# A change to a kernel

A Trainium2 kernel in raw Bass. Each change is traced through the code before it is run; then its result is given, and at the end why.

## The inputs

From the reference program:

~~~python
D_MODEL = 2048
BATCH = 1
SEQ = 256
DEPTH = 1
CTX_LEN = 256
GRID_W = 64
GLA_HEADS = 4
GLA_V_WIDTH = D_MODEL // 2
GLA_K_WIDTH = GLA_V_WIDTH // 2
GLA_HEAD_K = GLA_K_WIDTH // GLA_HEADS
GLA_HEAD_V = GLA_V_WIDTH // GLA_HEADS
GLA_GATE_RANK = 16
GLA_GATE_TEMP = 16.0
GLA_CHUNK = 64
HY_WIDTH = D_MODEL // 2
HY_EMB_DIM = 33
HY_FILTER_HIDDEN = 64
HY_N_INNER = 2
HY_FAST_DECAY = 0.3
HY_SLOW_DECAY = 1.5
HY_DECAY_TARGET = 1e-2
FFN_HIDDEN = ((8 * D_MODEL // 3 + 255) // 256) * 256
NORM_EPS = 1e-6
IN_SIZES = (GLA_K_WIDTH, GLA_K_WIDTH, GLA_V_WIDTH, GLA_GATE_RANK, GLA_GATE_RANK,
            GLA_V_WIDTH, 3 * HY_WIDTH, 2 * D_MODEL)
IN_WIDTH = sum(IN_SIZES)
IN_OFFSETS = tuple(sum(IN_SIZES[:i + 1]) for i in range(len(IN_SIZES) - 1))
CTX_COL_START = IN_SIZES[0]
CTX_COL_END = sum(IN_SIZES[:5])
kernel_name = "hybrid_gla_hyena_dit_layer"
~~~

The reference program's inputs, by name, type and shape:

~~~text
x: float32 [1, 256, 2048]
c: float32 [1, 2048]
ctx: float32 [1, 256, 2048]
c_ctx: float32 [2048]
w_ada: float32 [1, 2048, 12288]
b_ada: float32 [1, 12288]
norm_pre_mix: float32 [1, 2048]
norm_post_mix: float32 [1, 2048]
norm_pre_ffn: float32 [1, 2048]
norm_post_ffn: float32 [1, 2048]
w_in: float32 [1, 2048, 10272]
gla_wg_f: float32 [1, 16, 512]
gla_bg_f: float32 [1, 512]
gla_wg_b: float32 [1, 16, 512]
gla_bg_b: float32 [1, 512]
gla_norm: float32 [1, 256]
hy_short_w: float32 [1, 3, 3072]
hy_short_b: float32 [1, 3072]
hy_emb_w: float32 [1, 33, 64]
hy_emb_b: float32 [1, 64]
hy_mlp_w: float32 [1, 2, 64, 64]
hy_mlp_b: float32 [1, 2, 64]
hy_freq: float32 [1, 3, 64]
hy_out_w: float32 [1, 64, 2048]
hy_skip: float32 [1, 1024]
p_gla: float32 [1, 1024, 2048]
p_hy: float32 [1, 1024, 2048]
w_out: float32 [1, 2048, 2048]
ffn_gate: float32 [1, 2048, 5632]
ffn_up: float32 [1, 2048, 5632]
ffn_down: float32 [1, 5632, 2048]
~~~

## The kernel

This version passes the check below. Parts that the changes do not touch are left out, as marked.

~~~python
import math
from contextlib import ExitStack
import numpy as np
import concourse.bass as bass
from concourse import mybir
D, SEQ, CTX = 2048, 256, 256
HEADS, DK, DV, RANK = 4, 128, 256, 16
KW_, VW_ = HEADS * DK, HEADS * DV
CHUNK, TEMP = 64, 16.0
HY, EMB, HID = 1024, 33, 64
FFN = 5632
EPS = 1e-6
P = 128
KD = D // P
C_Q, C_K, C_V, C_LR = 0, KW_, 2 * KW_, 2 * KW_ + VW_
C_G = C_LR + 2 * RANK
C_ZH = C_G + VW_
C_MG = C_ZH + 3 * HY
K_ID, K_ONE, K_TRI, K_TRC, K_REL, K_FWD = 0, 128, 256, 640, 896, 1408
K_END = K_FWD + 1024
def layer(nc, x, c, ctxt, c_ctx, w_ada, b_ada, n_pre_mix, n_post_mix, n_pre_ffn, n_post_ffn, w_in,
# ... lines 22 to 25 left out
    ALU, ACT = mybir.AluOpType, mybir.ActivationFunctionType
    MUL, ADD, SUB = ALU.mult, ALU.add, ALU.subtract
    es = ExitStack()
    with es:
# ... lines 30 to 36 stand in the diff
        ARENA = O_EVC + 2048
        es.enter_context(nc.sbuf_tensor("arena", [P, ARENA], u8))
# ... lines 39 to 54 stand in the diff
        filt_f = at("filt_f", O_HX + 24 * KB, [P, HY])
        filt_b = at("filt_b", O_HX + 28 * KB, [P, HY])
        toks = at("toks", O_M + 16 * KB, [P, 4, D])
        outw = at("outw", O_ACC, [HID, D])
        modrow = at("modrow", O_A2, [2, D])
        junk = at("junk", O_GB, [P, D])
        hdn = at("hdn", O_RAW, [HID, 2, 256])
        hdt = at("hdt", O_RAW + 2 * KB, [HID, 4, 256])
        ztile = at("ztile", O_RAW + 6 * KB, [EMB, 256])
        embw = at("embw", O_RAW + 7 * KB, [EMB, HID])
        mlpw = at("mlpw", O_RAW + 7 * KB + 256, [HID, 2, HID])
        vrow1 = at("vrow1", O_RAW + 8 * KB, [P, P])
        vrow2 = at("vrow2", O_RAW + 8 * KB + 512, [112, P])
        evt = at("evt", O_GB, [P, 2, 512])
        wgz = at("wgz", O_GB + 4 * KB, [33, 1024])
# ... lines 70 to 74 left out
        lr = at("lr", O_M + 32 * KB, [33, 512])
# ... lines 76 to 91 left out
        em = at("em", O_GB, [P, 2, 2, P])
# ... lines 93 to 104 left out
        mer = at("mer", O_HX, [P, KD, 512], f32r)
# ... lines 106 to 113 left out
        hx2 = at("hx2", O_HX, [P, KD, 512], f32r)
# ... lines 115 to 117 left out
        yo = at("yo", O_HX, [P, 2, D])
        junk2 = at("junk2", O_M, [P, 2, D])
# ... lines 120 to 122 left out
        modc = at("modc", O_COL + 960, [P, 6, KD])
        cs = at("cs", O_COL + 1344, [P, 2, KD])
# ... lines 125 to 137 left out
        def bank(b, n=1):
            return ps[:, 512 * b:512 * (b + n)]
# ... lines 140 to 142 left out
        s_const = sem("s_const")
        s_vec = sem("s_vec")
        s_zero = sem("s_zero")
        s_pick = sem("s_pick")
        s_toks = sem("s_toks")
        s_win = sem("s_win")
        ada_in = [sem(f"ada_in{i}") for i in range(4)]
        ada_mm, ada_sum = sem("ada_mm"), sem("ada_sum")
# ... lines 151 to 157 stand in the diff
        a2_in = [sem(f"a2_in{i}") for i in range(2)]
        a2_done = sem("a2_done")
        s_wgz, s_kks, s_kkl, s_inv = sem("s_wgz"), sem("s_kks"), sem("s_kkl"), sem("s_inv")
        s_row = [sem(f"s_row{i}") for i in range(4)]
        s_x1 = sem("s_x1")
        j_act, j_dve, j_pe = sem("j_act"), sem("j_dve"), sem("j_pe")
        j_sum, j_xn, w_sq = sem("j_sum"), sem("j_xn"), sem("w_sq")
        n_pe, n_act, n_dve = sem("n_pe"), sem("n_act"), sem("n_dve")
        f_act, f_add, f_up = sem("f_act"), sem("f_add"), sem("f_up")
        f_silu, f_dve = sem("f_silu"), sem("f_dve")
        hs_hi, hs_lo = sem("hs_hi"), sem("hs_lo")
        e_act, e_dve = sem("e_act"), sem("e_dve")
        y_done = sem("y_done")
        y_sq, y_row = sem("y_sq"), sem("y_row")
        s_out = sem("s_out")
        c_act, c_dve, c_pe = sem("c_act"), sem("c_dve"), sem("c_pe")
        GROUPS = ([("lr", 0, 4), ("kv", 0, 8), ("kv", 1, 8), ("kv", 2, 8)]
# ... lines 175 to 178 left out
        UNITS = [(n, kind, i, q, q == cnt - 1) for n, (kind, i, cnt) in enumerate(GROUPS)
                 for q in range(cnt)]
        NM = len(UNITS)
        NG = FFN // 256
        NF = 8 * NG
# ... lines 184 to 187 left out
        def banks_of(n):
            kind, i, _ = GROUPS[n]
            if kind == "lr":
                return 4
            if kind in ("kv", "p", "w"):
                return 4 * (i % 2)
            return 4 + 2 * (n % 2)
# ... lines 195 to 211 left out
        def upto(table, engine, n):
            return sum(engine in s[3] for s in table[:n + 1])
# ... lines 214 to 220 left out
        A2_CHUNK = [3, 4, 2, 5]
        A2_AT = ([a for a in range(32)] + [37 + int(1.7 * a) for a in range(32)]
                 + [97 + int(1.7 * a) for a in range(32)] + [162 + int(1.9 * a) for a in range(32)])
        def a2_at(u):
            return [a for a, v in enumerate(A2_AT) if v == u]
        START = [("turn", 0, -9, "pda"), ("turn", 1, 3, "pd")]
# ... lines 227 to 242 left out
        def unit_source(u):
            n, kind, i, q, last = UNITS[u]
            w3 = w_in.rearrange("(k p) n -> p k n", p=P)
            if kind == "lr":
# ... lines 247 to 249 left out
            if kind in ("q", "g", "zh", "mg"):
                c0 = {"q": C_Q, "g": C_G, "zh": C_ZH, "mg": C_MG}[kind] + 256 * i
                return w3[:, 4 * q:4 * q + 4, c0:c0 + 256], 4
# ... lines 253 to 257 left out
        def _(sp):
            for v, r0, nr in ((c, 0, 16), (c_ctx, 16, 16)):
                sp.dma_start(vrow1[r0:r0 + nr, :], v.rearrange("a (r n) -> (a r) n", n=P)
                             ).then_inc(s_vec1, 16)
            sp.dma_start(cp[:, K_ID:K_ONE + P], k_pack[:, K_ID:K_ONE + P]).then_inc(s_id, 16)
            for v, r0, nr in ((b_ada[:, 0:2 * D], 32, 32), (b_ada[:, 3 * D:5 * D], 64, 32),
                              (n_pre_mix, 96, 16), (n_pre_ffn, 112, 16)):
                sp.dma_start(vrow1[r0:r0 + nr, :], v.rearrange("a (r n) -> (a r) n", n=P)
                             ).then_inc(s_vec1, 16)
            ada = w_ada.rearrange("(k p) n -> p k n", p=P)
            for n in range(N_ADA):
                if n == 4:
                    for j, t in enumerate((x, ctxt)):
                        sp.dma_start(toks[:, 2 * j:2 * j + 2, :],
                                     t.rearrange("(t p) n -> p t n", p=P)).then_inc(s_toks, 16)
                if n >= 4:
                    ada_done(sp, n - 4)
                sp.dma_start(ada_raw[:, n % 4, :], ada[:, n % KD, D * (n // KD):D * (n // KD + 1)]
                             ).then_inc(ada_in[n % 4], 16)
            sp.wait_ge(t_sem["p"], upto(START, "p", startno("filt", 1)))
# ... lines 278 to 318 stand in the diff
                    sp.dma_start(out[P * t:P * (t + 1), 1024 * hh:1024 * (hh + 1)],
                                 yo[:, t, 1024 * hh:1024 * (hh + 1)]).then_inc(s_out, 16)
            sp.wait_ge(s_out, 64)
        @block.gpsimd
        def _(pool):
            pool.dma_start(outw[:], out_w).then_inc(s_win, 16)
            pool.dma_start(win[:], k_win.rearrange("(t p) n -> p t n", p=P)).then_inc(s_win, 16)
            pool.wait_ge(s_zero, 3)
# ... lines 327 to 345 stand in the diff
            pool.dma_start(acc[:], n_post_ffn.broadcast_to([P, D])).then_inc(s_row[3], 16)
        @block.scalar
        def _(act):
# ... lines 349 to 364 left out
            def start_step(n):
                name, i, _, order = START[n]
                enter_step(act, "a", START, t_sem, n)
                done = t_sem["a"]
                if name == "turn":
                    nc.scalar.activation(cs[:].rearrange("p a k -> p (a k)"), col1[:, 0:2 * KD],
# ... lines 371 to 373 left out
                elif name == "rows":
                    if i:
                        act.wait_ge(t_sem["p"], upto(START, "p", startno("cols")))
                    nc.scalar.activation(modrow[:], ps[0:2, 0:D], ACT.Copy).then_inc(done, 1)
                elif name == "spec":
                    nc.scalar.activation(kk[:, i].rearrange("p a n -> p (a n)"), bank(4, 4),
                                         ACT.Copy).then_inc(done, 1)
                elif name == "square":
# ... lines 382 to 385 left out
                    nc.scalar.activation(st[:, 4:8], st[:, 0:4], ACT.Sqrt, bias=eps[:, 0:1],
                                         scale=1.0 / D).then_inc(done, 1)
            for n in start_at(-9):
                if "a" in START[n][3]:
                    start_step(n)
            for n in range(N_ADA + 1):
                for s in start_at(n):
# ... lines 393 to 403 stand in the diff
                if j == 0:
                    act.wait_ge(t_sem["d"], upto(START, "d", len(START) - 1))
                if j >= 2:
# ... lines 407 to 417 left out
            def evac(n):
                kind, i, cnt = GROUPS[n]
                b = banks_of(n)
                act.wait_ge(mm_done, last_unit(n) + 1)
                if kind == "lr":
                    nc.scalar.activation(evc[0:32], halves(b, 1)[0:32], ACT.Copy).then_inc(ev_act, 1)
                elif kind == "kv":
                    act.wait_ge(t_sem["d"], upto(START, "d", len(START) - 1))
                    dst = kl[:] if i == 0 else vl[:, :, 512 * (i - 1):512 * i]
                    nc.scalar.activation(dst, bank(b, 2).rearrange("p (t n) -> p t n", t=2),
                                         ACT.Copy).then_inc(ev_act, 1)
# ... lines 429 to 436 left out
                else:
                    act.wait_ge(ev_dve, n)
                    if kind == "p":
                        nc.scalar.activation(evh[:], halves(b + 2, 1), ACT.Copy)
                    nc.scalar.activation(evc[:], halves(b, 1), ACT.Copy).then_inc(ev_act, 1)
# ... lines 442 to 446 left out
            def step(n):
# ... lines 448 to 458 left out
                elif name == "ctxs":
                    nc.scalar.activation(s0[:].rearrange("p a n -> p (a n)"), bank(0, 4), ACT.Copy
                                         ).then_inc(done, 1)
                elif name == "kturn":
                    nc.scalar.activation(kt[:].rearrange("p a n -> p (a n)"), bank(0, 2), ACT.Copy
# ... lines 464 to 470 left out
                elif name == "mix":
                    nc.scalar.activation(ot[:, 2 * i:2 * i + 2, :],
                                         bank(0).rearrange("p (e n) -> p e n", e=2), ACT.Copy)
# ... lines 474 to 479 left out
                elif name == "uturn":
                    nc.scalar.activation(ut[:].rearrange("p a n -> p (a n)"), bank(0, 4), ACT.Copy
                                         ).then_inc(done, 1)
            for uu in range(NM):
# ... lines 484 to 486 left out
                if done >= 0 and UNITS[done][4]:
                    evac(UNITS[done][0])
                if done >= 2 and UNITS[done - 2][4] and UNITS[done - 2][1] == "mg":
                    gates(UNITS[done - 2][0])
                for n in steps_at(done):
# ... lines 492 to 500 stand in the diff
            nc.scalar.activation(st[:, 18:20], st[:, 16:18], ACT.Sqrt, bias=eps[:, 0:1],
                                 scale=1.0 / D).then_inc(j_act, 1)
            for t in range(2):
# ... lines 504 to 506 left out
                if t == 0:
                    for uu in (NM, NM + 1):
                        first_high(uu)
            act.wait_ge(j_act, 3)
            nc.scalar.activation(st[:, 24:26], st[:, 22:24], ACT.Sqrt, bias=eps[:, 0:1],
                                 scale=1.0 / D).then_inc(j_act, 1)
            for uu in (NM + 2, NM + 3):
                first_high(uu)
            for j in range(KD):
                act.wait_ge(n_pe, j + 1)
                if j >= 2:
                    act.wait_ge(n_dve, j - 1)
                nc.scalar.activation(evt2[:, j % 2, :], bank(4 + j % 4)[:, 0:256], ACT.Identity,
                                     bias=modc[:, 5, j:j + 1], scale=modc[:, 4, j:j + 1]
                                     ).then_inc(n_act, 1)
# ... lines 522 to 531 stand in the diff
                    if j in (10, 18):
                        k = (j - 10) // 8
                        act.wait_ge(mm_done, it * 16 + (NM + 8 * k + 8))
                        act.wait_ge(f_dve, it * 2 + (k + 1))
                        nc.scalar.activation(ft[:, 0].rearrange("p (t n) -> p t n", t=2),
                                             halves(4 * k, 1), ACT.Copy)
                        nc.scalar.activation(ft[:, 1].rearrange("p (t n) -> p t n", t=2),
                                             halves(4 * k + 2, 1), ACT.Copy).then_inc(f_act, 1)
# ... lines 540 to 543 left out
            def hidden_high(kt_i, slot, it=None):
                if kt_i >= 4:
                    if it is None:
                        act.wait_ge(mm_done, NM + NF + 2 * (kt_i - 3))
                    else:
                        act.wait_ge(mm_done, it * 8 + (NM + NF + 2 * (kt_i - 3)))
                src = hf[:, kt_i, :] if it is None else \
                    hf[:, bass.ds(it * 4 + kt_i, 1), :].rearrange("p a n -> p (a n)")
                nc.scalar.activation(hs[:, slot, 0:256], src, ACT.Copy).then_inc(hs_hi, 1)
# ... lines 553 to 555 left out
            for j in range(4, 8):
                if j % 2 == 0:
                    hidden_high(j // 2, j // 2)
                high_at(NM + NF, j, j % 4)
            with act.Fori(0, (FFN // P - 4) // 4) as it:
                for j in range(8, 16):
                    if j % 2 == 0:
                        hidden_high(j // 2, j // 2 % 4, it)
                    high_at(NM + NF, j, j % 4, it, 8)
# ... lines 565 to 569 left out
            nc.scalar.activation(st[:, 30:32], st[:, 28:30], ACT.Sqrt, bias=eps[:, 0:1],
                                 scale=1.0 / D).then_inc(e_act, 1)
        @block.vector
        def _(dve):
# ... lines 574 to 583 left out
            def start_step(n):
                name, i, _, order = START[n]
                enter_step(dve, "d", START, t_sem, n)
                done = t_sem["d"]
# ... lines 588 to 608 left out
                elif name == "filt":
# ... lines 610 to 616 left out
                    V.tensor_tensor(filt_o[:, i, :], filt_f[:], filt_b[:], SUB).then_inc(done, 1)
                elif name == "cols":
                    for k in range(2):
                        m = bank(4)[:, 0:2 * KD].rearrange("p (j k) -> p k j", k=2)[:, k, :]
                        if i == 0:
                            ins = V.tensor_tensor(modc[:, 2 + k, :], m,
                                                  col1[:, B_SH1:B_SH1 + KD], ADD)
                        else:
                            link(V.tensor_tensor(modc[:, k, :], m, col1[:, B_SC1:B_SC1 + KD], ADD))
                            ins = V.scalar_tensor_tensor(modc[:, k, :], modc[:, k, :], 1.0,
                                                         col1[:, N_MIX:N_MIX + KD], ADD, MUL)
# ... lines 628 to 635 left out
            for n in start_at(-9):
                if "d" in START[n][3]:
                    start_step(n)
            for n in range(N_ADA + 1):
                if n < N_ADA:
                    dve.wait_ge(ada_in[n % 4], 16 * (n // 4 + 1))
                    if n == 0:
                        dve.wait_ge(t_sem["a"], 1)
                    for v in range(2):
                        d, w = dacc[:, n // KD, v, :], ada_raw[:, n % 4, ADA_PE:]
                        col = cs[:, v, n % KD:n % KD + 1]
                        if n % KD == 0:
                            V.tensor_scalar(d, w, col, None, MUL).then_inc(ada_sum, 1)
                        else:
                            dve.wait_ge(ada_sum, 2 * n + v - 1)
                            V.scalar_tensor_tensor(d, w, col, d, MUL, ADD).then_inc(ada_sum, 1)
# ... lines 652 to 663 stand in the diff
                        unit_low(uu)
                dve.wait_ge(m_act, j + 1)
                if j == 0:
                    dve.wait_ge(t_sem["p"], upto(START, "p", len(START) - 1))
                e = evt[:, j % 2, :].rearrange("p (s n) -> p s n", s=2)
                link(V.tensor_copy(hxc[:, :, j, 0:256], e))
                V.tensor_tensor(hxc[:, :, j, 256:512], e, hxc[:, :, j, 0:256].bitcast(f32), SUB
                                ).then_inc(m_dve, 1)
            V.memset(lr[32:33, :], 1.0)
            def evac(n):
                kind, i, cnt = GROUPS[n]
                b = banks_of(n)
                dve.wait_ge(ev_act, n + 1)
                if kind == "lr":
                    V.tensor_tensor(lr[0:32, :].rearrange("p (t n) -> p t n", t=2),
                                    halves(b, 0)[0:32], evc[0:32], ADD).then_inc(ev_dve, 1)
                elif kind == "kv":
                    dst = kc[:] if i == 0 else vc[:, :, 512 * (i - 1):512 * i]
                    V.tensor_copy(dst, bank(b + 2, 2).rearrange("p (t n) -> p t n", t=2)
# ... lines 683 to 687 left out
                elif kind in ("g", "mg"):
                    if kind == "g":
                        dve.wait_ge(x_sem["p"], upto(STEPS, "p", stepno("ctxs")))
                    dst = (g if kind == "g" else mg)[:, 2 * i:2 * i + 2]
                    V.tensor_tensor(dst, halves(b, 0), evc[:], ADD).then_inc(ev_dve, 1)
                elif kind == "zh":
                    link(V.tensor_tensor(evc[:], halves(b, 0), evc[:], ADD))
                    part, tile0 = i // 4, 2 * (i % 4)
                    dst = (x0[:, tile0:tile0 + 2], u_[:, tile0:tile0 + 2], zc[:])[part]
                    taps = lambda k, j: col2[:, SH_W + 24 * k + j:SH_W + 24 * k + j + 1]
                    for t in range(2):
                        j = 2 * i + t
                        ins = V.tensor_scalar(dst[:, t], evc[:, t], taps(1, j),
# ... lines 701 to 725 left out
            def gated(i):
                dve.wait_ge(mm_done, last_unit(N_GRP["w"][i]) + 1)
                if i == 0:
                    dve.wait_ge(x_sem["d"], upto(STEPS, "d", stepno("row")))
# ... lines 730 to 734 left out
            def a2(a):
                r = a % 32
                dve.wait_ge(a2_in[a % 2], 16 * (a // 2 + 1))
                src, dst = a2raw[:, a % 2, :], acc[:, 1024 * (r % 2):1024 * (r % 2 + 1)]
                if r < 2:
                    if a == 0:
                        dve.wait_ge(t_sem["p"], upto(START, "p", len(START) - 1))
                    elif 32 <= a < 96:
                        dve.wait_ge(x_sem["p"], upto(STEPS, "p", stepno("red", a // 32 - 1)))
                    elif a >= 96:
                        dve.wait_ge(x_sem["d"], upto(STEPS, "d", stepno("row")))
                    V.tensor_scalar(dst, src, cs[:, 0, 0:1], None, MUL).then_inc(a2_done, 1)
                else:
                    dve.wait_ge(a2_done, a - 1)
                    V.scalar_tensor_tensor(dst, src, cs[:, 0, r // 2:r // 2 + 1], dst, MUL, ADD
                                           ).then_inc(a2_done, 1)
            def step(n):
# ... lines 752 to 757 left out
                elif name == "red" and i == 1:
                    link(V.tensor_tensor(modc[:, 4, :], bank(0)[:, 0:KD], col1[:, B_SC2:B_SC2 + KD],
                                         ADD))
                    V.scalar_tensor_tensor(modc[:, 4, :], modc[:, 4, :], 1.0,
                                           col1[:, N_FFN:N_FFN + KD], ADD, MUL).then_inc(done, 1)
# ... lines 763 to 768 left out
                elif name == "decay":
                    dst = lac if i else la
# ... lines 771 to 795 left out
                elif name == "score":
# ... lines 797 to 807 left out
                    for d in range(2):
                        for t in range(2):
                            c0 = 1536 + 256 * d + P * t
# ... lines 811 to 814 left out
                elif name == "onorm":
# ... lines 816 to 819 left out
                    elif i == 2:
                        dve.wait_ge(done, upto(STEPS, "d", n - 1))
                        for e in range(2):
                            ins = V.tensor_tensor(o4[:, :, e, :], o4[:, :, e, :], ssq[:], MUL)
                    else:
                        dve.wait_ge(done, upto(STEPS, "d", n - 1))
# ... lines 826 to 830 left out
                elif name == "dft":
                    dve.wait_ge(s_kkl, 16)
                    f, half = i // 2, slice(512 * (i % 2), 512 * (i % 2) + 512)
# ... lines 834 to 850 left out
                elif name == "cut":
                    src, dst = ((ot, ohl), (yhy, yhl))[i]
                    link(V.tensor_copy(dst[:, :, 0:256], src[:]))
                    V.tensor_tensor(dst[:, :, 256:512], src[:], dst[:, :, 0:256].bitcast(f32), SUB
                                    ).then_inc(done, 1)
            for uu in range(NM):
                if uu not in EARLY:
                    unit_low(uu)
                for a in a2_at(uu):
                    a2(a)
                done = uu - LAG
                if done >= 0 and UNITS[done][4]:
                    if UNITS[done][1] == "w":
                        gated(UNITS[done][2])
                    else:
                        evac(UNITS[done][0])
# ... lines 867 to 887 left out
                    ins = V.tensor_scalar(xn[:, t, cols], x1[:, t, cols], st[:, 26 + t:27 + t],
                                          None, MUL)
                ins.then_inc(j_xn, 1)
# ... lines 891 to 897 stand in the diff
                link(V.tensor_copy(hx2[:, j, 0:256], evt2[:, j % 2, :]))
                V.tensor_tensor(hx2[:, j, 256:512], evt2[:, j % 2, :],
                                hx2[:, j, 0:256].bitcast(f32), SUB).then_inc(n_dve, 1)
# ... lines 901 to 912 stand in the diff
                        V.tensor_tensor(ft[:, 2].rearrange("p (t n) -> p t n", t=2),
                                        halves(4 * k, 0),
                                        ft[:, 0].rearrange("p (t n) -> p t n", t=2), ADD
# ... lines 916 to 928 left out
            def hidden_low(kt_i, slot, it=None):
                dve.wait_ge(hs_hi, (kt_i + 1) if it is None else it * 4 + (kt_i + 1))
                src = hf[:, kt_i, :] if it is None else \
                    hf[:, bass.ds(it * 4 + kt_i, 1), :].rearrange("p a n -> p (a n)")
                V.tensor_tensor(hs[:, slot, 256:512], src, hs[:, slot, 0:256].bitcast(f32), SUB
                                ).then_inc(hs_lo, 1)
            for k in range(2):
                hidden_low(k, k)
# ... lines 937 to 948 stand in the diff
            dve.wait_ge(e_act, 1)
            link(V.reciprocal(st[:, 32:34], st[:, 30:32]))
            dve.wait_ge(y_row, 2)
# ... lines 952 to 957 left out
        def _(pe):
            mm, turn = nc.tensor.matmul, nc.tensor.transpose
            def start_step(n):
                name, i, _, order = START[n]
                enter_step(pe, "p", START, t_sem, n)
                done = t_sem["p"]
# ... lines 964 to 971 left out
                elif name == "sine":
                    w, v = (embw[:], ztile[:]) if i == 0 else (mlpw[:, i - 1, :], hdn[:, (i - 1) % 2, :])
                    mm(ps[0:HID, 2048:2304], w, v, start=True, stop=True).then_inc(done, 1)
                elif name == "filt":
                    if i == 0:
                        pe.wait_ge(s_win, 32)
                    for k in range(4):
                        ins = mm(bank(4 + k), hdn[:, 0, P * i:P * (i + 1)],
                                 outw[:, 512 * k:512 * (k + 1)], start=True, stop=True)
                    ins.then_inc(done, 1)
                elif name == "spec":
                    for k, src in enumerate((filt_e, filt_o)):
                        for half in range(2):
                            for t in range(2):
                                ins = mm(bank(4 + 2 * k + half),
# ... lines 987 to 990 left out
                elif name == "rows":
                    pe.wait_ge(ada_sum, 2 * KD * (i + 1))
                    pe.wait_ge(s_pick, 3)
                    for c0, c1 in ((ADA_PE, 1536), (1536, D)):
                        for v in range(2):
                            ins = mm(ps[0:2, c0:c1], pick[:, v:v + 2],
                                     dacc[:, i, v, c0 - ADA_PE:c1 - ADA_PE], start=(v == 0),
                                     stop=(v == 1))
                    ins.then_inc(done, 1)
                elif name == "cols":
                    for j in range(KD):
# ... lines 1002 to 1004 left out
            for n in start_at(-9):
                if "p" in START[n][3]:
                    start_step(n)
            pe.wait_ge(t_sem["a"], 1)
            for n in range(N_ADA + 1):
                if n < N_ADA:
                    pe.wait_ge(ada_in[n % 4], 16 * (n // 4 + 1))
                    if n == KD:
                        pe.wait_ge(t_sem["a"], upto(START, "a", startno("rows")))
                    k = n % KD
                    for c0, c1 in ((0, 512), (512, 1024), (1024, ADA_PE)):
                        ins = mm(ps[0:2, c0:c1], cs[:, :, k], ada_raw[:, n % 4, c0:c1],
                                 start=(k == 0), stop=(k == KD - 1))
                    ins.then_inc(ada_mm, 1)
                for s in start_at(n):
                    if "p" in START[s][3]:
                        start_step(s)
            pe.wait_ge(t_sem["d"], upto(START, "d", len(START) - 1))
            def turn_tokens(j):
                if j >= 4:
                    pe.wait_ge(m_act, j - 3)
                for t in range(4):
# ... lines 1027 to 1045 stand in the diff
                        pe.wait_ge(ev_act, n - 1)
                    if kind == "p" and i == 0:
                        for e in "pda":
                            if e != "p":
                                pe.wait_ge(x_sem[e], upto(STEPS, e, len(STEPS) - 1))
                    if kind == "kv" and i == 0:
                        pe.wait_ge(m_dve, KD)
                pe.wait_ge(lo_done, uu + 1)
                if kind == "lr":
                    for kq in range(4):
# ... lines 1056 to 1089 stand in the diff
                name, i, _, order = STEPS[n]
                enter_step(pe, "p", STEPS, x_sem, n)
                done = x_sem["p"]
                if name == "red":
                    pe.wait_ge(a2_done, 32 * (i + 1))
# ... lines 1095 to 1097 left out
                    if i < 2:
                        for j in range(KD):
                            ins = mm(bank(0)[:, j:j + 1], acc[:, P * j:P * (j + 1)], ones[:, 0:1],
                                     start=True, stop=True)
                    else:
                        for q in range(4):
                            ins = mm(bank(q), ones, acc[:, 512 * q:512 * (q + 1)], start=True,
                                     stop=True)
                elif name == "decay":
                    if i:
                        pe.wait_ge(s_wgz, 64)
                    for t in range(2):
                        for d in range(2):
                            ins = mm(bank(2 * t + d), lr[:, 256 * i + P * t:256 * i + P * (t + 1)],
                                     wgz[:, 512 * d:512 * (d + 1)], start=True, stop=True)
                elif name == "ctxw":
                    for d in range(2):
                        for t in range(2):
                            far = 1 - t if (t == 0) == (d == 0) else None
                            cols = slice(512 * d, 512 * (d + 1))
                            ins = mm(bank(2 * d + t), tri[d], lac[:, t, cols], start=True,
                                     stop=far is None)
                            if far is not None:
                                ins = mm(bank(2 * d + t), tri[2], lac[:, far, cols], start=False,
# ... lines 1122 to 1141 left out
                elif name == "cum":
                    if i:
                        head_squares()
                    for d in range(2):
                        for t in range(2):
                            c0 = 512 * d + 256 * t
# ... lines 1148 to 1150 left out
                elif name == "score":
                    for half in (1, 0):
# ... lines 1153 to 1161 left out
                        for d in range(2 if half else 0):
                            for t in range(2):
                                c0 = 1536 + 256 * d + P * t
# ... lines 1165 to 1168 left out
                elif name == "mix":
                    for e in range(2):
# ... lines 1171 to 1175 left out
                        for d in range(2):
                            for ch in range(4):
# ... lines 1178 to 1180 left out
                                c0 = 256 * e + 64 * ch
# ... lines 1182 to 1192 left out
                elif name == "dft":
                    f, half = i // 2, i % 2
                    for ri in range(2):
                        for t in range(2):
                            ins = mm(bank(ri), fwd[:, t, 256 * ri + P * f:256 * ri + P * (f + 1)],
                                     ut[:, t, 512 * half:512 * (half + 1)], start=(t == 0),
                                     stop=(t == 1))
                elif name == "idft":
                    pe.wait_ge(s_inv, 16)
                    for k in range(4):
                        ch = 4 * i + k
                        for m in range(4):
                            ins = mm(ps[:, 256 * k:256 * (k + 1)],
# ... lines 1206 to 1208 left out
            def head_squares():
                for e in range(2):
                    ins = mm(bank(3)[:, 0:SEQ], ones, o2[:, e, :], start=(e == 0), stop=(e == 1))
                return ins
            for j in range(KD):
# ... lines 1214 to 1217 left out
            for uu in range(NM):
# ... lines 1219 to 1223 left out
            pe.wait_ge(a2_done, 128)
            pe.wait_ge(ev_act, N_GRP["w"][0] + 1)
            pe.wait_ge(j_dve, 2)
            for q in range(4):
                ins = mm(bank(q), ones, acc[:, 512 * q:512 * (q + 1)], start=True, stop=True)
            ins.then_inc(j_pe, 1)
            def ffn_unit(j, it=None):
                k, up, q = j // 8, j // 4 % 2, j % 4
                if j % 8 == 0:
                    pe.wait_ge(f_up, k + 1 if it is None else it * 2 + (k + 3))
                pe.wait_ge(lo_done, NM + j + 1 if it is None else it * 16 + (NM + 16 + j + 1))
                for kq in range(4):
# ... lines 1236 to 1242 stand in the diff
                if j % 8 == 0:
                    pe.wait_ge(j_xn, j // 8 + 1)
                if j == 0:
                    pe.wait_ge(j_dve, 4)
# ... lines 1247 to 1257 left out
            pe.wait_ge(n_act, KD)
# ... lines 1259 to 1263 left out
            def down(kts, it=None):
                for kt_i in kts:
                    off = 0 if it is None else it
                    pe.wait_ge(hs_lo, (kt_i + 1) if it is None else it * 4 + (kt_i + 1))
                    for half in range(2):
                        uu = NM + NF + 2 * kt_i + half
                        pe.wait_ge(lo_done, (uu + 1) if it is None else it * 8 + (uu + 1))
# ... lines 1271 to 1277 stand in the diff
            down(range(4))
            with pe.Fori(0, FFN // P // 4 - 2) as it:
                down(range(4, 8), it)
            down(range(FFN // P - 4, FFN // P - 1))
            kt_i = FFN // P - 1
            pe.wait_ge(hs_lo, kt_i + 1)
            pe.wait_ge(lo_done, NM + NF + 2 * kt_i + 2)
            for t in range(2):
# ... lines 1286 to 1292 stand in the diff
    f = np.float32
    j, i = np.meshgrid(np.arange(P), np.arange(P), indexing="ij")
    same = j // CHUNK == i // CHUNK
# ... lines 1296 to 1326 left out
_INS = ["x", "c", "ctx", "c_ctx", "w_ada", "b_ada", "norm_pre_mix", "norm_post_mix", "norm_pre_ffn",
        "norm_post_ffn", "w_in", "gla_wg_f", "gla_bg_f", "gla_wg_b", "gla_bg_b", "gla_norm",
# ... lines 1329 to 1356 left out
~~~

## The check

Each version is built for the chip and then run in the instruction-level simulator with its race detector on. The run must end, and the outputs must be finite and agree with the reference within bounds. A version can fail by a data race, a semaphore race, a deadlock, NaN or inf, wrong values, a read of memory that it has not written, or a refusal by the build. The simulator fills memory that was never written with NaN and refuses most reads of bytes that still belong to an earlier tile.

## Change 1, to the kernel above

~~~diff
--- before.py
+++ after.py
@@ -30,7 +30,7 @@
         def sem(name):
             return es.enter_context(nc.semaphore(name))
         KB = 1024
-        O_RAW, O_HI, O_LO, O_A2, O_ACC, O_GB = 0, 16 * KB, 32 * KB, 48 * KB, 56 * KB, 64 * KB
+        O_RAW, O_HI, O_A2, O_ACC, O_GB = 0, 32 * KB, 48 * KB, 56 * KB, 64 * KB
         O_HX, O_RC, O_M, O_C = 72 * KB, 104 * KB, 136 * KB, 192 * KB
         O_COL = O_C + K_END * 4
         O_EVC = O_COL + 1728
@@ -39,16 +39,17 @@
         BASE = nc.sbuf_base - ARENA
         def at(name, off, shape, dt=f32):
             return nc.alloc_sbuf_tensor_at(name, shape, dt, offset=BASE + off)
-        raw = at("raw", O_RAW, [P, 4, 1024])
+        RING = 8
+        raw = at("raw", O_RAW, [P, RING, 1024])
+        lo = at("lo", O_RAW, [P, RING, 1024], f32r)
         hi = at("hi", O_HI, [P, 4, 1024], f32r)
-        lo = at("lo", O_LO, [P, 4, 1024], f32r)
         a2raw = at("a2raw", O_A2, [P, 2, 1024])
         acc = at("acc", O_ACC, [P, D])
         grow = at("grow", O_GB, [P, D])
         hxc = at("hxc", O_HX, [P, 2, KD, 512], f32r)
         hx, hc = hxc[:, 0], hxc[:, 1]
         ada_raw = at("ada_raw", O_RC, [P, 4, D])
-        dacc = at("dacc", O_HI, [P, 2, 2, 768])
+        dacc = at("dacc", O_RAW + 16 * KB, [P, 2, 2, 768])
         filt_e = at("filt_e", O_HX, [P, 2, HY])
         filt_o = at("filt_o", O_HX + 8 * KB, [P, 2, HY])
         win = at("win", O_HX + 16 * KB, [P, 2, HY])
@@ -151,7 +152,7 @@
         s_id, s_vec1 = sem("s_id"), sem("s_vec1")
         t_sem = {e: sem(f"start_{e}") for e in "pda"}
         m_pe, m_act, m_dve = sem("m_pe"), sem("m_act"), sem("m_dve")
-        w_in_s = [sem(f"w_in{i}") for i in range(4)]
+        w_in_s = [sem(f"w_in{i}") for i in range(RING)]
         hi_done, lo_done, mm_done = sem("hi_done"), sem("lo_done"), sem("mm_done")
         ev_act, ev_dve, gate_done = sem("ev_act"), sem("ev_dve"), sem("gate_done")
         x_sem = {e: sem(f"step_{e}") for e in "pda"}
@@ -278,41 +279,29 @@
             sp.wait_ge(t_sem["d"], upto(START, "d", startno("filt", 1)))
             sp.wait_ge(t_sem["a"], upto(START, "a", startno("filt", 1)))
             for uu in range(NM):
-                if uu >= 4:
-                    sp.wait_ge(hi_done, uu - 3)
-                    sp.wait_ge(lo_done, uu - 3)
+                if uu >= RING:
+                    sp.wait_ge(mm_done, uu - RING + 1)
                 srcw, kt_n = unit_source(uu)
                 width = srcw.shape[1] * srcw.shape[2]
-                dst = raw[:, uu % 4, 0:width].rearrange("p (k n) -> p k n", k=kt_n)
-                sp.dma_start(dst, srcw).then_inc(w_in_s[uu % 4], 16)
-                for a in (a2_at(uu - 2) if uu < NM - 1 else a2_at(uu - 2) + a2_at(uu - 1)):
-                    if a == 0:
-                        sp.wait_ge(t_sem["p"], upto(START, "p", len(START) - 1))
-                    if a >= 2:
-                        sp.wait_ge(a2_done, a - 1)
-                    r = a % 32
-                    c0 = D * A2_CHUNK[a // 32] + 1024 * (r % 2)
-                    sp.dma_start(a2raw[:, a % 2, :], ada[:, r // 2, c0:c0 + 1024]
-                                 ).then_inc(a2_in[a % 2], 16)
+                dst = raw[:, uu % RING, 0:width].rearrange("p (k n) -> p k n", k=kt_n)
+                sp.dma_start(dst, srcw).then_inc(w_in_s[uu % RING], 16)
             gate3 = w_gate.rearrange("(k p) n -> p k n", p=P)
             up3 = w_up.rearrange("(k p) n -> p k n", p=P)
             with sp.Fori(0, NG // 2) as it:
                 for j in range(16):
                     w3 = (gate3, up3)[j // 4 % 2]
-                    sp.wait_ge(hi_done, it * 16 + (NM + j - 3))
-                    sp.wait_ge(lo_done, it * 16 + (NM + j - 3))
-                    sp.dma_start(raw[:, j % 4, :].rearrange("p (k n) -> p k n", k=4),
+                    sp.wait_ge(mm_done, it * 16 + (NM + j - RING + 1))
+                    sp.dma_start(raw[:, (NM + j) % RING, :].rearrange("p (k n) -> p k n", k=4),
                                  w3[:, 4 * (j % 4):4 * (j % 4) + 4,
                                     bass.ds(it * 512 + 256 * (j // 8), 256)]
-                                 ).then_inc(w_in_s[j % 4], 16)
+                                 ).then_inc(w_in_s[(NM + j) % RING], 16)
             with sp.Fori(0, FFN // P // 4) as it:
                 for j in range(8):
-                    sp.wait_ge(hi_done, it * 8 + (NM + NF + j - 3))
-                    sp.wait_ge(lo_done, it * 8 + (NM + NF + j - 3))
-                    sp.dma_start(raw[:, j % 4, :],
+                    sp.wait_ge(mm_done, it * 8 + (NM + NF + j - RING + 1))
+                    sp.dma_start(raw[:, (NM + NF + j) % RING, :],
                                  w_down[bass.ds(it * 512 + P * (j // 2), P),
                                         1024 * (j % 2):1024 * (j % 2) + 1024]
-                                 ).then_inc(w_in_s[j % 4], 16)
+                                 ).then_inc(w_in_s[(NM + NF + j) % RING], 16)
             for t in range(2):
                 for hh in range(2):
                     sp.wait_ge(e_dve, 1 + 2 * t + hh)
@@ -327,19 +316,38 @@
             for dst, srcw in ((wgz[0:RANK, 0:KW_], wg_f), (wgz[RANK:2 * RANK, KW_:2 * KW_], wg_b),
                               (wgz[32:33, 0:KW_], bg_f), (wgz[32:33, KW_:2 * KW_], bg_b)):
                 pool.dma_start(dst, srcw).then_inc(s_wgz, 16)
+            ada = w_ada.rearrange("(k p) n -> p k n", p=P)
+            def a2_load(a):
+                if a >= 2:
+                    pool.wait_ge(a2_done, a - 1)
+                r = a % 32
+                c0 = D * A2_CHUNK[a // 32] + 1024 * (r % 2)
+                pool.dma_start(a2raw[:, a % 2, :], ada[:, r // 2, c0:c0 + 1024]
+                               ).then_inc(a2_in[a % 2], 16)
             pool.wait_ge(t_sem["a"], upto(START, "a", startno("spec", 1)))
             pool.dma_start(kk_dram, kk[:].rearrange("p a b n -> p (a b n)")).then_inc(s_kks, 16)
+            pool.wait_ge(t_sem["p"], upto(START, "p", len(START) - 1))
+            for a in range(64):
+                a2_load(a)
             for e in "pda":
                 pool.wait_ge(x_sem[e], upto(STEPS, e, stepno("onorm", 3)))
             pool.wait_ge(s_kks, 16)
             pool.dma_start(kk2[:].rearrange("p a b n -> p (a b n)"), kk_dram).then_inc(s_kkl, 16)
             pool.dma_start(inv[:], k_inv.rearrange("k p n -> p k n")).then_inc(s_inv, 16)
+            for a in range(64, 80):
+                a2_load(a)
             pool.wait_ge(x_sem["d"], upto(STEPS, "d", stepno("dft", 3)))
             pool.dma_start(grow[:], b_ada[:, 2 * D:3 * D].broadcast_to([P, D])).then_inc(s_row[0], 16)
+            for a in range(80, 96):
+                a2_load(a)
             pool.wait_ge(x_sem["p"], upto(STEPS, "p", stepno("red", 2)))
             pool.dma_start(acc[:], n_post_mix.broadcast_to([P, D])).then_inc(s_row[1], 16)
+            for a in range(96, 120):
+                a2_load(a)
             pool.wait_ge(ev_dve, N_GRP["w"][0])
             pool.dma_start(x1[:], x.rearrange("(t p) n -> p t n", p=P)).then_inc(s_x1, 16)
+            for a in range(120, 128):
+                a2_load(a)
             pool.wait_ge(j_dve, 4)
             pool.dma_start(grow[:], b_ada[:, 5 * D:6 * D].broadcast_to([P, D])).then_inc(s_row[2], 16)
             pool.wait_ge(j_pe, 1)
@@ -393,11 +401,11 @@
                     if "a" in START[s][3]:
                         start_step(s)
             def cut_high(uu):
-                act.wait_ge(w_in_s[uu % 4], 16 * (uu // 4 + 1))
+                act.wait_ge(w_in_s[uu % RING], 16 * (uu // RING + 1))
                 if uu >= 4:
                     act.wait_ge(mm_done, uu - 3)
                 width = 512 if UNITS[uu][1] == "lr" else 1024
-                nc.scalar.activation(hi[:, uu % 4, 0:width], raw[:, uu % 4, 0:width], ACT.Copy
+                nc.scalar.activation(hi[:, uu % 4, 0:width], raw[:, uu % RING, 0:width], ACT.Copy
                                      ).then_inc(hi_done, 1)
             for j in range(KD):
                 act.wait_ge(m_pe, j + 1)
@@ -492,9 +500,9 @@
                     if "a" in STEPS[n][3]:
                         step(n)
             def first_high(uu):
-                act.wait_ge(w_in_s[uu % 4], 16 * (uu // 4 + 1))
+                act.wait_ge(w_in_s[uu % RING], 16 * (uu // RING + 1))
                 act.wait_ge(mm_done, uu - 3)
-                nc.scalar.activation(hi[:, uu % 4, :], raw[:, uu % 4, :], ACT.Copy
+                nc.scalar.activation(hi[:, uu % 4, :], raw[:, uu % RING, :], ACT.Copy
                                      ).then_inc(hi_done, 1)
             evac(N_GRP["w"][1])
             act.wait_ge(j_sum, 1)
@@ -522,10 +530,11 @@
             def high_at(base_u, j, slot, it=None, per=16):
                 uu = base_u + j
                 off = 0 if it is None else it * per
-                use = 0 if it is None else it * (per // 4 * 16)
-                act.wait_ge(w_in_s[slot], use + 16 * (uu // 4 + 1))
+                use = 0 if it is None else it * (per // RING * 16)
+                act.wait_ge(w_in_s[uu % RING], use + 16 * (uu // RING + 1))
                 act.wait_ge(mm_done, off + (uu - 3))
-                nc.scalar.activation(hi[:, slot, :], raw[:, slot, :], ACT.Copy).then_inc(hi_done, 1)
+                nc.scalar.activation(hi[:, slot, :], raw[:, uu % RING, :], ACT.Copy
+                                     ).then_inc(hi_done, 1)
             with act.Fori(0, NG // 2) as it:
                 for j in range(4, 20):
                     high_at(NM, j, j % 4, it)
@@ -652,12 +661,12 @@
                 for s in start_at(n):
                     if "d" in START[s][3]:
                         start_step(s)
-            def cut_low(slot, width=1024):
-                V.tensor_tensor(lo[:, slot, 0:width], raw[:, slot, 0:width],
-                                hi[:, slot, 0:width].bitcast(f32), SUB).then_inc(lo_done, 1)
+            def cut_low(uu, width=1024):
+                V.tensor_tensor(lo[:, uu % RING, 0:width], raw[:, uu % RING, 0:width],
+                                hi[:, uu % 4, 0:width].bitcast(f32), SUB).then_inc(lo_done, 1)
             def unit_low(uu):
                 dve.wait_ge(hi_done, uu + 1)
-                cut_low(uu % 4, 512 if UNITS[uu][1] == "lr" else 1024)
+                cut_low(uu, 512 if UNITS[uu][1] == "lr" else 1024)
             for j in range(KD):
                 for uu, (before, _) in EARLY.items():
                     if before == j:
@@ -891,7 +900,7 @@
             for j in range(KD):
                 if j % 4 == 2:
                     dve.wait_ge(hi_done, NM + j // 4 + 1)
-                    cut_low(j // 4)
+                    cut_low(NM + j // 4)
                 dve.wait_ge(n_act, j + 1)
                 if j == 0:
                     dve.wait_ge(mm_done, NM)
@@ -901,12 +910,12 @@
             dve.wait_ge(s_row[3], 16)
             dve.wait_ge(f_up, 2)
             V.tensor_tensor(grow[:], grow[:], acc[:], MUL).then_inc(f_dve, 1)
-            def low_at(uu, slot, it=None, per=16):
+            def low_at(uu, it=None, per=16):
                 dve.wait_ge(hi_done, (uu + 1) if it is None else it * per + (uu + 1))
-                cut_low(slot)
+                cut_low(uu)
             with dve.Fori(0, NG // 2) as it:
                 for j in range(4, 20):
-                    low_at(NM + j, j % 4, it)
+                    low_at(NM + j, it)
                     if j in (10, 18):
                         k = (j - 10) // 8
                         dve.wait_ge(f_act, it * 2 + (k + 1))
@@ -937,12 +946,12 @@
             for j in range(4, 8):
                 if j % 2 == 0:
                     hidden_low(j // 2, j // 2)
-                low_at(NM + NF + j, j % 4)
+                low_at(NM + NF + j)
             with dve.Fori(0, (FFN // P - 4) // 4) as it:
                 for j in range(8, 16):
                     if j % 2 == 0:
                         hidden_low(j // 2, j // 2 % 4, it)
-                    low_at(NM + NF + j, j % 4, it, 8)
+                    low_at(NM + NF + j, it, 8)
             for t in range(2):
                 dve.wait_ge(y_sq, t + 1)
                 V.tensor_tensor(yo[:, t, :], bank(4 * t, 4), grow[:], MUL).then_inc(y_row, 1)
@@ -1027,19 +1036,19 @@
                     ins = turn(bank(j % 4)[:, P * t:P * (t + 1)], toks[:, t, P * j:P * (j + 1)],
                                ident)
                 ins.then_inc(m_pe, 1)
-            def tile_products(b, slot, c0, feat, k, first, last):
-                mm(bank(b), hi[:, slot, c0:c0 + P], feat[:, k, :], start=first, stop=False)
-                return mm(bank(b)[:, 0:256], lo[:, slot, c0:c0 + P], feat[:, k, 0:256],
+            def tile_products(b, uu, c0, feat, k, first, last):
+                mm(bank(b), hi[:, uu % 4, c0:c0 + P], feat[:, k, :], start=first, stop=False)
+                return mm(bank(b)[:, 0:256], lo[:, uu % RING, c0:c0 + P], feat[:, k, 0:256],
                           start=False, stop=last)
-            def token_products(b, feat, t, k, slot, c0, first, last):
+            def token_products(b, feat, t, k, uu, c0, first, last):
                 h_, l_ = feat[:, k, P * t:P * (t + 1)], feat[:, k, 256 + P * t:256 + P * (t + 1)]
-                w_h, w_l = hi[:, slot, c0:c0 + 512], lo[:, slot, c0:c0 + 512]
+                w_h, w_l = hi[:, uu % 4, c0:c0 + 512], lo[:, uu % RING, c0:c0 + 512]
                 mm(bank(b), h_, w_h, start=first, stop=False)
                 mm(bank(b), h_, w_l, start=False, stop=False)
                 return mm(bank(b), l_, w_h, start=False, stop=last)
             def unit(uu):
                 n, kind, i, q, _ = UNITS[uu]
-                b, slot = banks_of(n), uu % 4
+                b = banks_of(n)
                 if q == 0:
                     if n >= 2:
                         pe.wait_ge(ev_dve, n - 1)
@@ -1056,34 +1065,34 @@
                         k = 4 * q + kq
                         if i == 0:
                             pe.wait_ge(m_dve, k + 1)
-                        tile_products(b, slot, P * kq, hx, k, k == 0, k == KD - 1)
-                        ins = tile_products(b + 1, slot, P * kq, hc, k, k == 0, k == KD - 1)
+                        tile_products(b, uu, P * kq, hx, k, k == 0, k == KD - 1)
+                        ins = tile_products(b + 1, uu, P * kq, hc, k, k == 0, k == KD - 1)
                 elif kind == "kv":
                     for kq in range(2):
                         k = 2 * q + kq
                         for s, feat in enumerate((hx, hc)):
                             for t in range(2):
-                                ins = token_products(b + 2 * s + t, feat, t, k, slot, 512 * kq,
+                                ins = token_products(b + 2 * s + t, feat, t, k, uu, 512 * kq,
                                                      k == 0, k == KD - 1)
                 elif kind in ("q", "g", "zh", "mg"):
                     for kq in range(4):
                         k = 4 * q + kq
                         for t in range(2):
-                            ins = tile_products(b + t, slot, 256 * kq + P * t, hx, k, k == 0,
+                            ins = tile_products(b + t, uu, 256 * kq + P * t, hx, k, k == 0,
                                                 k == KD - 1)
                 elif kind == "p":
                     feat, bb = (ohl, b) if q < 2 else (yhl, b + 2)
                     for kq in range(4):
                         k = 4 * (q % 2) + kq
                         for t in range(2):
-                            ins = tile_products(bb + t, slot, 256 * kq + P * t, feat, k, k == 0,
+                            ins = tile_products(bb + t, uu, 256 * kq + P * t, feat, k, k == 0,
                                                 k == 7)
                 else:
                     if i == 0:
                         pe.wait_ge(ev_dve, N_GRP["p"][q // 2] + 1)
                     for t in range(2):
                         for s in range(2):
-                            ins = token_products(b + 2 * t + s, mer, t, q, slot, 512 * s, q == 0,
+                            ins = token_products(b + 2 * t + s, mer, t, q, uu, 512 * s, q == 0,
                                                  q == KD - 1)
                 ins.then_inc(mm_done, 1)
             def step(n):
@@ -1236,7 +1245,7 @@
                     if it is None and j < 4:
                         pe.wait_ge(n_dve, 4 * q + kq + 1)
                     for t in range(2):
-                        ins = tile_products(4 * k + 2 * up + t, q, 256 * kq + P * t, hx2,
+                        ins = tile_products(4 * k + 2 * up + t, NM + j, 256 * kq + P * t, hx2,
                                             4 * q + kq, q == kq == 0, 4 * q + kq == KD - 1)
                 ins.then_inc(mm_done, 1)
             for j in range(KD):
@@ -1271,7 +1280,7 @@
                         for t in range(2):
                             for s in range(2):
                                 ins = token_products(4 * t + 2 * half + s, hs, t, kt_i % 4,
-                                                     uu % 4, 512 * s, kt_i == 0,
+                                                     uu, 512 * s, kt_i == 0,
                                                      kt_i == FFN // P - 1)
                         ins.then_inc(mm_done, 1)
             pe.wait_ge(f_up, NG + 2)
@@ -1286,7 +1295,7 @@
                 for half in range(2):
                     for s in range(2):
                         ins = token_products(4 * t + 2 * half + s, hs, t, kt_i % 4,
-                                             2 * (kt_i % 2) + half, 512 * s, False, True)
+                                             NM + NF + 2 * kt_i + half, 512 * s, False, True)
                 ins.then_inc(y_done, 1)
 TWO_PI = (6.28125, float(np.float32(0.0019350051879882812)), 2 * math.pi - 6.28125 - 0.0019350051879882812)
 def constants():
~~~

### Trace

1. Hunks in order.
   - Memory map: O_LO goes and O_HI becomes 32 KB. `raw` grows to eight 4 KB slots, `lo` aliases it, and `dacc` is renamed to O_RAW + 16 KB.
   - `w_in_s` becomes eight semaphores.
   - SP: ring waits change from `hi_done`/`lo_done` to `mm_done`, and the `a2raw` loads leave the queue.
   - Pool: gains `a2_load` in five batches.
   - ACT: `cut_high`, `first_high` and `high_at` index raw by `uu % RING`.
   - DVE: `cut_low(uu)` works in place.
   - PE: products take `uu`, with hi at `uu % 4` and lo at `uu % RING`.

2. Space. raw covers 0 to 32 KB and hi covers 32 to 48 KB; a2raw still begins at 48 KB. ARENA does not grow. dacc is 2*2*768*4 = 12 KB, at 16 to 28 KB, the same bytes as before. Those bytes were hi slots 0 to 2; they are now raw slots 4, 5 and 6. hdn, hdt, ztile, embw, mlpw, vrow1 and vrow2 lie within 0 to 9 KB, which is raw slots 0 to 2.

3. Ring counts. Slot s gets one DMA per eight units, so unit uu needs 16*(uu//8+1). Unit 0 needs 16 on w_in0, unit 8 needs 32, and unit 12 needs 32 on w_in4. In the gate loop a trip has 16 units, two per slot, and `use = it * (per // RING * 16)` gives 32. In the down loop it gives 16 for 8 units. Both agree with the SP index `(NM + j) % RING`.

4. Can a raw slot be refilled while still read? SP waits `mm_done >= uu - RING + 1`: unit 8 needs 1, unit 12 needs 5. PE does unit 0 only after `lo_done >= 1`, DVE cuts only after `hi_done`, and ACT reads raw before it increments `hi_done`. So the matmul's completion covers all three readers. In the gate loop the value is it*16 + NM + j - 7, the same formula. The last down unit is NM+NF+87 and needs NM+NF+80; units before kt 43 bring the count to NM+NF+86. That wait is reachable.

5. Is the in-place cut sound? `lo[...]` overwrites `raw[...]` elementwise from raw and hi, with output and first input at identical offsets, so each element is read before its own write. Inputs and output are in SBUF, legal for VectorE. ACT's read of the same raw slot is ordered by the `hi_done` wait. hi keeps four slots: ACT waits `mm_done >= uu - 3`, so the earlier hi is used up. PE's wait on `lo_done` follows the write that it reads.

6. hi slot agreement. ACT writes `hi[:, slot]` with slot = j % 4, and DVE and PE read `uu % 4`. These match when NM and NM+NF are multiples of four. The old PE used q = j % 4 for the gate units and `uu % 4` for the down units against the same ACT slots, which required that. NF = 8*22 = 176 is a multiple of four.

7. Pool's `a2_load`. Load a waits `a2_done >= a - 1`, so load a-2 has been consumed from the same half. Loads 0 and 1 overwrite `modrow` at O_A2; `pool.wait_ge(t_sem["p"], upto(START, "p", len(START) - 1))` stands before them. The `a2_in` parity counts match DVE's 16*(a//2+1). That closes the buffer itself.

8. Can the batches lock? Load 64 waits for onorm 3, while DVE meets a = 64 at unit 97, before that trip's `steps_at`. Load 80 waits for dft 3, and DVE meets it at 97+int(27.2) = 124. Load 96 follows red 2, which needs 96 loads, already issued. Load 120 waits for `ev_dve`, and DVE meets it at 162+45 = 207. The step positions, GROUPS and LAG are left out, so a lock is possible but not shown.

9. Which waits went with the removed SP block? The old SP issued unit 2's DMA, then ran `a2_at(0)`. A2_AT[0] is 0, so a = 0 made SP wait for `t_sem["p"]` to reach the end of START before unit 3. From unit 4 on it also waited for hi_done and lo_done. Both are gone from SP: the START wait moved to Pool, and for uu < 8 there is now no wait inside the loop.

10. Question: what orders the DMAs of units 4, 5 and 6 after dacc's last use? DVE writes `dacc[:, 1]` through n = 31, and PE's `rows` 1 waits `ada_sum >= 2 * KD * 2` = 64, then reads `dacc[:, i, v, ...]`. Before the unit loop SP waits only for `filt` 1 on p, d and a. Its last ada load, n = 31, waits `ada_done(27)`, so trips 28 to 31 are not covered by that wait.

11. Does `filt` 1 come after `rows` 1? The positions in START are left out. Sine and filt need vectors, `outw` and `win`, but no ada product. They use banks 4 to 7, while the ada matmuls and rows hold banks 0 to 3, a layout suited to running the filter during the ada stream. `rows` 1 cannot run before n = 31. The filt-1 wait also frees exactly the hdn scratch under the old raw. With filt before rows 1, SP can issue unit 4 into 16 to 20 KB while DVE still accumulates in dacc or PE has yet to read it.

12. Does queue order save it? Units 4 to 6 are queued behind ada 28 to 31 on the same SP queue. Per the Trainium skill's DMA page, completion is not FIFO per issuing engine, and nothing there waits for DVE or PE anyway. No semaphore leads from rows 1 to SP. Slots 0 to 2 stay covered by filt 1; slot 3 has no printed alias, and slot 7 is above dacc.

13. Weighing. The ring counts, the in-place cut and the Pool reload close on printed waits. The open fault is dacc under raw slots 4 to 6, after the START wait left SP. It is met at the prefetch of units 4 to 6, before any a2 batch could lock, and a race detector would report the unordered DMA write against dacc accesses. The unseen order of filt 1 and rows 1 is the only thing that could close it. Forecast: a data race on dacc, with a lock over Pool's batches second.

Verdict before the run: it fails with a data race (chance of passing: 24 in 100).

### Result

The version failed with a data race.

~~~text
RaceCondition: Single-core race (core 0)
WRITE(raw_49) without proper synchronization with prior op WRITE(dacc_57) which is DVE instruction #104, but this WRITE is only synchronized with DVE instructions through #101. The current op is SDMA packets on HWDGE queue of SP (qSPDynamicHW) engines 0,1,2,3,4,5,6,7,8,9,10,11,12,13,14,15 (#46 on engine 0).
Prior Instruction I-2716 : DVE TensorScalarPtr wait:S[ada_sum]>=57 out=[dt.float32@dacc_57_set+1536:[[3072, 128], [1, 768]]] in=[dt.float32@ada_raw_56_set+3328:[[8192, 128], [1, 768]], dt.float32@cs_130_set+13:[[32, 128], [1, 1]], dt.float32@dacc_57_set+1536:[[3072, 128], [1, 768]]] op0=AluOpType.mult reverse0=False op1=AluOpType.add reverse1=False apply_transpose=False is_tensor_scalar_addr=False is_scalar_tensor_tensor=True is_tensor_tensor_scan=False negate_second_output=False  update:S[ada_sum]++1
Current Instruction I-241 :  SP DMACopy out=[dt.float32@raw_49_set+5120:[[8192, 128], [512, 2], [1, 512]]] in=[dt.float32@in_w_in_set+2630144:[[10272, 128], [1314816, 2], [1, 512]]] queue=qSPDynamicHW mode=Copy oob_is_err=True cce_op=AluOpType.bypass single_packet=False ant_dge_precooked=True  update:S[w_in5]+=16
~~~

## Trying a fix

Steps 9 to 11 found it. `raw_49`+5120 with `w_in5` is unit 5, at 20 to 24 KB; `dacc_57`+1536 with `ada_sum` >= 57 is n = 29, v = 0, at 22 to 25 KB. SP needs the removed START wait back before unit 4.

~~~diff
--- before.py
+++ after.py
@@ -280,4 +280,6 @@
             sp.wait_ge(t_sem["a"], upto(START, "a", startno("filt", 1)))
             for uu in range(NM):
+                if uu == 4:
+                    sp.wait_ge(t_sem["p"], upto(START, "p", len(START) - 1))
                 if uu >= RING:
                     sp.wait_ge(mm_done, uu - RING + 1)
~~~

The full PE count of START includes `rows` 1, which waits for `ada_sum` at 64 and reads `dacc`, so units 4 to 6 then follow every write and read of it. The earlier SP held this wait even before unit 3, so it should add no lock. What remains is a second fault hidden so far: Pool's batches may lock if `onorm` 3 or `dft` 3 comes after DVE's loads 64 or 80, since the step positions are left out. Chance of passing: 80 in 100.

The patched version passed the check.

The run confirms that holding SP back at unit 4 cures the fault, and Pool's batches did not lock in it; the patched version was not run on a chip. The patch orders more than needed. "SP needs the removed START wait back before unit 4" is false: slot 4 lies under `dacc[:, 0]` alone, unit 5 is the first that needs it, and `rows` 1 would do. Given up is issuing units 4 to 7 before PE ends START.

## Why change 1 failed

The deciding rule comes from the message: the DMA's write must be synchronized with the prior one. The Trainium skill's architecture page says that engines synchronize only through semaphores, and none led from `rows` 1 or the last sums to SP before this write. Before the change raw ended at 16 KB, and `dacc` lay under `hi`, which ACT, not a DMA, writes. On a chip. The sums could thus be overwritten by weights, or the weights by sums (not run).

The trace in hindsight. Steps 11 and 13 reach too far in counting unit 4: slot 4 (16 to 20 KB) lies wholly under `dacc[:, 0]` (16 to 22 KB), which DVE last writes at n = 15 and which PE reads before its own n = 16, where it waits for ACT's `rows` step. That SP follows these accesses before unit 4 rests on `ada_done`, whose body is left out; the message agrees, for it names unit 5, not the earlier unit 4. Steps 9 and 10 decided it: the START wait left SP, and `ada_done(27)` leaves trips 28 to 31 open.

Step 11 rested on unprinted START positions and only argued that filt 1 precedes `rows` 1. The message settles that SP's waits cover DVE only through #101, short of #104. Step 8 also rested on left-out step positions. Its possible lock over Pool's batches stands unchanged in the patched version, which ran to the end, so that doubt is settled for this check.

To carry over. When a DMA ring grows over scratch bytes, or loads leave its queue, list the waits that left with them. Then check for each slot that a wait before its first DMA follows the last access to the scratch bytes under that slot.
